# A change to a kernel

A Trainium2 kernel in raw Bass. Each change is traced through the code before it is run; then its result is given, and at the end why.

## The inputs

From the reference program:

~~~python
D_MODEL = 1024
BATCH = 1
SEQ = 1024
DEPTH = 2
DEC_BATCH = 8
DEC_SEQ = 8
PAST_LEN = 8192
PAGE_SIZE = 128
N_EVEN = (DEPTH + 1) // 2
N_ODD = DEPTH // 2
HEAD_DIM = 64
SB_HEADS = 8
SB_WIDTH = SB_HEADS * HEAD_DIM
SB_BLOCK = 128
SSM_WIDTH = D_MODEL // 2
SSM_GROUP = 16
SSM_GROUPS = SSM_WIDTH // SSM_GROUP
SSM_STATE = 64
DIL_PATTERNS = ((128, 1), (512, 4), (2048, 16))
DIL_HEADS = 4
DIL_WIDTH = DIL_HEADS * HEAD_DIM
DIL_BLOCK = 128
ML_HEADS = 4
ML_HEAD_DIM = 128
ML_WIDTH = ML_HEADS * ML_HEAD_DIM
ML_CHUNK = 64
D_FF = 4 * D_MODEL
ROPE_THETA = 10000.0
LN_EPS = 1e-5
DN_ALPHA = (2 * DEPTH) ** 0.25
DN_BETA = (8 * DEPTH) ** -0.25
EVEN_IN = 3 * SB_WIDTH + SSM_WIDTH
EVEN_OUT = SB_WIDTH + SSM_WIDTH
ODD_IN = 3 * len(DIL_PATTERNS) * DIL_WIDTH + 4 * ML_WIDTH + 2 * ML_HEADS
ODD_OUT = DIL_WIDTH + ML_WIDTH
kernel_name = "hybrid_sb_s5_dilated_mlstm_step"
~~~

The reference program's inputs, by name, type and shape:

~~~text
x_prompt: float32 [1, 1024, 1024]
x_sample: float32 [8, 8, 1024]
cache_sb_kv: float32 [1, 640, 128, 2, 8, 64]
state_ssm: float32 [1, 8, 2, 32, 64]
cache_dil0_kv: float32 [1, 8, 128, 2, 4, 64]
cache_dil1_kv: float32 [1, 8, 512, 2, 4, 64]
cache_dil2_kv: float32 [1, 8, 2048, 2, 4, 64]
state_mlstm_c: float32 [1, 8, 4, 128, 128]
state_mlstm_n: float32 [1, 8, 4, 128]
state_mlstm_m: float32 [1, 8, 4]
page_table: int32 [8, 64]
w_in_even: float32 [1, 1024, 2048]
w_out_even: float32 [1, 1024, 1024]
sb_bias: float32 [1, 8]
ssm_lambda_re: float32 [1, 32, 64]
ssm_lambda_im: float32 [1, 32, 64]
ssm_log_dt: float32 [1, 32]
ssm_b_re: float32 [1, 32, 64, 16]
ssm_b_im: float32 [1, 32, 64, 16]
ssm_c_re: float32 [1, 32, 16, 64]
ssm_c_im: float32 [1, 32, 16, 64]
ssm_d: float32 [1, 32, 16]
ssm_w_glu: float32 [1, 512, 512]
w_in_odd: float32 [1, 1024, 4360]
w_out_odd: float32 [1, 768, 1024]
mlstm_b_if: float32 [1, 2, 4]
ln_mix_g: float32 [2, 1024]
ln_mix_b: float32 [2, 1024]
ln_ffn_g: float32 [2, 1024]
ln_ffn_b: float32 [2, 1024]
ffn_w1: float32 [2, 1024, 4096]
ffn_w2: float32 [2, 4096, 1024]
~~~

## The kernel

This version passes the check below. Parts that the changes do not touch are left out, as marked.

~~~python
from contextlib import ExitStack
import numpy as np
import concourse.bass as bass
import concourse.mybir as mybir
F32 = mybir.dt.float32
I32 = mybir.dt.int32
F32R = mybir.dt.float32r
ALU = mybir.AluOpType
ACT = mybir.ActivationFunctionType
AX = mybir.AxisListType
P = 128
SEQ = 1024
# ... lines 13 to 93 left out
def turn_and_project(K, T, xH, xL, qT_at, uT_at):
    nc, io = K.nc, K.io
    w_in = io["w_in_even"][0].rearrange("(k p) n -> p k n", p=P)
    RING, PIECES, NB = 4, 4, 6
    PK = KD // PIECES
    with ExitStack() as ctx:
# ... lines 100 to 146 left out
        def low_tile(v, t):
            r = rows_of(t)
            for h in range(2):
                f, cols = slice(4 * h, 4 * h + 4), slice(t * P, t * P + r)
                v.wait_ge(x_high, 2 * t + h + 1)
                v.tensor_tensor(xL[:, f, cols], turn_b[h][:, :, 0:r], xH[:, f, cols].bitcast(F32), ALU.subtract).then_inc(x_low, 1)
# ... lines 153 to 278 left out
def stick_prompt(K, T, I, space):
# ... lines 280 to 284 left out
    with ExitStack() as ctx:
# ... lines 286 to 301 left out
        with nc.Block() as block:
# ... lines 303 to 404 left out
            def _(a):
                def shares(k):
# ... lines 407 to 409 left out
                    for hh in range(2):
# ... lines 411 to 413 left out
                        ins = a.activation(l[:, u % LS, n0:n1], zp[k % 2][hh][:, 0:n1 - n0], ACT.Sigmoid, bias=less[:, h:h + 1], scale=-HD ** -0.5)
                        if n1 == ke:
                            ins.then_inc(left, 1)
                    for hh in range(2):
# ... lines 418 to 420 left out
                        a.activation(z[u % ZS][:, n0:n1], zp[k % 2][hh][:, 0:n1 - n0], ACT.Sigmoid, bias=bias[:, h:h + 1], scale=HD ** -0.5).then_inc(read, 1)
# ... lines 422 to 492 left out
def stick_sample(K, T, I, factors):
    nc, io = K.nc, K.io
    with ExitStack() as ctx:
# ... lines 496 to 511 left out
        S = {n: K.sem("ss_" + n) for n in (
            "set", "qbd", "zn", "dve", "wn", "wnt", "wntc", "pvn", "newacc", "k_turned", "logits",
            "share", "kept", "summed", "weights", "w_turned", "wT_ready", "pv_done", "om", "sel", "out", "znc", "nkept", "nsh")}
# ... lines 515 to 517 left out
        with nc.Block() as block:
# ... lines 519 to 696 left out
            def _(a):
# ... lines 698 to 703 left out
                def shares(g):
# ... lines 705 to 707 left out
                    a.activation(l[:, g % 3, 0:2 * PAGE], zb[g % 2][:, 0:2 * PAGE], ACT.Sigmoid, bias=less[:, :], scale=-HD ** -0.5).then_inc(S["kept"], 1)
                    if g >= 2:
                        a.wait_ge(S["weights"], g - 1)
                    a.activation(z[:, g % 2, :], zb[g % 2][:, 0:2 * PAGE], ACT.Sigmoid, bias=bias[:, :], scale=HD ** -0.5).then_inc(S["share"], 1)
# ... lines 712 to 720 left out
                a.activation(flat(ln_[:, :, :]), flat(zn[:, :, :]), ACT.Sigmoid, bias=less[:, :], scale=-HD ** -0.5).then_inc(S["nkept"], 1)
                a.wait_ge(S["nkept"], 1)
                a.activation(flat(zn[:, :, :]), flat(zn[:, :, :]), ACT.Sigmoid, bias=bias[:, :], scale=HD ** -0.5).then_inc(S["nsh"], 1)
# ... lines 724 to 735 left out
SG, SC, SS = 32, 16, 64
SJ = SG * SS // P
# ... lines 738 to 744 left out
LC = DS
# ... lines 746 to 769 left out
class SpaceFactors:
    def __init__(self, K, I, ctx):
        self.K, self.I = K, I
# ... lines 773 to 782 left out
    def scalar(self, a):
# ... lines 784 to 789 left out
        a.activation(m8, lrdt, ACT.Exp, scale=float(LC)).then_inc(self.mag_set, 1)
# ... lines 791 to 795 left out
    def vector(self, v):
# ... lines 797 to 860 left out
        while m < LC:
            er, ei = pw[:, 0, 1:m + 1, :], pw[:, 1, 1:m + 1, :]
            lr_, li_ = (pw[:, r, m:m + 1, :].to_broadcast([P, m, SJ]) for r in range(2))
            parts = [small[:, n * 4 * SJ:n * 4 * SJ + m * SJ].rearrange("p (t j) -> p t j", j=SJ) for n in range(4)]
            for part, x, y in zip(parts, (er, ei, er, ei), (lr_, li_, li_, lr_)):
# ... lines 866 to 874 left out
        while m < NCH:
            nj = min(SJ, QUARTER * NCH // m)
            for j in range(0, SJ, nj):
                js = slice(j, j + nj)
                er, ei = E[:, 0, js, 0:m], E[:, 1, js, 0:m]
                lr_, li_ = (E[:, r, js, m - 1:m].to_broadcast([P, nj, m]) for r in range(2))
                ta, tb_ = (q[:, 0:nj * m].rearrange("p (j m) -> p j m", j=nj) for q in (ea, eb))
                beside(v.tensor_tensor(ta, er, lr_, ALU.mult))
# ... lines 883 to 885 left out
                beside(v.tensor_tensor(ta, er, li_, ALU.mult))
# ... lines 887 to 890 left out
def state_space(K, T, I, F):
# ... lines 892 to 894 left out
    with ExitStack() as ctx:
# ... lines 896 to 910 left out
        W = LC * SJ * SC
# ... lines 912 to 919 left out
        S = {n: K.sem("s5_" + n) for n in ("h0ld", "cld", "padz", "kz", "caz", "own", "wr", "wi",
                                           "cturn", "cS", "hturn", "h0", "wturn", "bT", "kd", "KT", "xd", "xc", "cat", "ca",
                                           "rin", "pin", "scan", "pback", "Hset", "Hn", "yd", "yc", "lastr", "fin", "fturn", "osem", "sto")}
        pw, bb, m8, E = F.pw, F.bb, F.m8, F.E
        halves = [(SS * a, slice(SC * a, SC * a + SC)) for a in range(2)]
        with nc.Block() as block:
# ... lines 926 to 950 left out
            def _(a):
                def clear(dst, sem):
                    zero = K.ident[:, 0:1].to_broadcast([P, dst.shape[1]])
                    a.activation(dst, zero, ACT.Copy, scale=0.0).then_inc(sem, 1)
# ... lines 955 to 957 left out
                for r in range(2):
                    a.wait_ge(S["cturn"], r + 1)
                    for lo, cols in halves:
                        src = tb[r][lo:lo + SS, :].rearrange("p (j c) -> p j c", c=2 * SC)[:, :, cols]
                        for dst in (cS[lo:lo + SS, r], cpad[lo:lo + SS, r, :, cols]):
                            a.activation(dst, src, ACT.Copy, scale=1.0 if r == 0 else -1.0).then_inc(S["cS"], 1)
# ... lines 964 to 966 left out
                a.activation(h0[:, 1], src[:, 1], ACT.Copy, scale=-1.0).then_inc(S["h0"], 1)
# ... lines 968 to 985 left out
            def _(v):
# ... lines 987 to 996 left out
                for r, (x, y, op, sem) in enumerate(((0, 1, ALU.subtract, S["wr"]), (1, 0, ALU.add, S["wi"]))):
                    beside(v.tensor_tensor(wide(wa), ap(0), ba(x), ALU.mult))
                    tt(wide(wb_), ap(1), ba(y), ALU.mult)
                    for lo, cols in halves:
                        step(v.tensor_tensor(pad[lo:lo + SS, r, :, :, cols], wide(wa)[lo:lo + SS], wide(wb_)[lo:lo + SS], op))
                    v.sem_inc(sem, 1)
                def output_weights():
# ... lines 1004 to 1008 left out
                    for r, op in enumerate((ALU.add, ALU.subtract)):
                        beside(v.tensor_tensor(wide(ca), cc(0), ap1(r), ALU.mult))
                        tt(wide(cb), cc(1), ap1(1 - r), ALU.mult)
                        for lo, cols in halves:
                            beside(v.tensor_tensor(CA[lo:lo + SS, r, :, :, cols], wide(ca)[lo:lo + SS], wide(cb)[lo:lo + SS], op))
# ... lines 1014 to 1017 left out
                def forward(q):
                    js = slice(QUARTER * q, QUARTER * (q + 1))
                    er, ei = E[:, 0, js, :], E[:, 1, js, :]
# ... lines 1021 to 1025 left out
                    beside(v.tensor_tensor(quarter(pa), xr, er, ALU.mult))
# ... lines 1027 to 1029 left out
                    beside(v.tensor_tensor(quarter(gi_), xi, er, ALU.mult))
# ... lines 1031 to 1040 left out
                def back(q):
                    js = slice(QUARTER * q, QUARTER * (q + 1))
                    er, ei = E[:, 0, js, :], E[:, 1, js, :]
                    gr_, gi_ = (quarter(G[q % 2][:, r, :]) for r in range(2))
                    beside(v.tensor_tensor(quarter(pa), gr_, er, ALU.mult))
# ... lines 1046 to 1050 left out
                    tt(quarter(pb), gi_, er, ALU.mult)
# ... lines 1052 to 1179 left out
def gate_and_project(K, T, ahead):
# ... lines 1181 to 1183 left out
    with ExitStack() as ctx:
# ... lines 1185 to 1192 left out
        with nc.Block() as block:
# ... lines 1194 to 1221 left out
            def _(a):
                for s in range(NG):
                    a.wait_ge(cubic, s + 1)
                    c = sq[:, :, tokens(s)]
                    a.activation(c, c, ACT.Sigmoid, scale=float(GELU_A * GELU_B)).then_inc(sig, 1)
# ... lines 1227 to 1243 left out
def project_and_norm(K, tag, weights, kt, residual, gain, bias, high_part, low, ahead, given=None, high_w=None):
    nc, io = K.nc, K.io
    LAG = 2
    with ExitStack() as ctx:
# ... lines 1248 to 1260 left out
        with nc.Block() as block:
# ... lines 1262 to 1329 left out
            def _(v):
                step = Chain(v, steps)
                def add(t):
# ... lines 1333 to 1339 left out
                    for c in range(2):
                        cols = slice(c * 512, (c + 1) * 512)
                        v.wait_ge(done, 2 * t + c + 1)
                        v.scalar_tensor_tensor(K.x[0:r, t, cols], K.x[0:r, t, cols], ALPHA, out_b[(2 * t + c) % 4][0:r, :],
                                               ALU.mult, ALU.add).then_inc(added, 1)
                        v.wait_ge(added, 2 * t + c + 1)
                        v.bn_stats(stats[0:r, t, c, :], K.x[0:r, t, cols]).then_inc(steps, 1)
# ... lines 1347 to 1361 left out
                def split_low(t):
                    r = rows_of(t)
                    for h in range(2):
                        v.wait_ge(high, 2 * t + h + 1)
                        f, cols = slice(4 * h, 4 * h + 4), slice(t * P, t * P + r)
                        v.tensor_tensor(low[:, f, cols], turn_b[(2 * t + h) % 4][:, :, 0:r], high_part[:, f, cols].bitcast(F32),
# ... lines 1368 to 1437 left out
def unit_of_up(pe, bank, u, w_high, w_low, xH, xL):
    (n0, nn), fs = THIRDS[u // KF], slice(u % KF * P, (u % KF + 1) * P)
    for k in range(KD):
        x_high, x_low = xH[:, k, n0:n0 + nn], xL[:, k, n0:n0 + nn]
        for n, (w, x) in enumerate(((w_high, x_high), (w_high, x_low), (w_low, x_high))):
            mm = pe.matmul(bank[:, 0:nn], w[:, k, fs], x, start=(k == 0 and n == 0), stop=(k == KD - 1 and n == 2))
    return mm
def feed_forward(K, tag, layer, xH, xL, first_w1, gain, bias, rows, ahead=None):
# ... lines 1446 to 1448 left out
    UP, DOWN = KF * 3, 2 * TT
    flat = lambda ap: ap.rearrange("p a b -> p (a b)")
    HSLOTS = 3
    with ExitStack() as ctx:
# ... lines 1453 to 1468 left out
        dn_b = [ctx.enter_context(nc.psum_tensor(f"{tag}_d{i}", [P, 512], F32)) for i in range(4)]
# ... lines 1470 to 1496 left out
        with nc.Block() as block:
# ... lines 1498 to 1535 left out
            def _(pe):
# ... lines 1537 to 1550 left out
                def go_down(i, c):
# ... lines 1552 to 1554 left out
                    for u in range(DOWN):
                        ts, cs = slice(u // 2 * P, (u // 2 + 1) * P), slice(u % 2 * 512, (u % 2 + 1) * 512)
                        pe.wait_ge(added, count(i, c, DOWN, u + 1))
                        bank = dn_b[(c * DOWN + u) % 4]
                        if u < DOWN - 2:
                            mm = products(bank[:, :], [((hh[:, s, k, ts], hl[:, s, k, ts]), (w2h[:, k, cs], w2l[:, k, cs])) for k in range(KF)])
                        else:
                            for n, (k, w) in enumerate((k, w) for k in range(KF) for w in (w2h, w2l)):
                                mm = pe.matmul(bank[:, :], hh[:, s, k, ts], w[:, k, cs], start=(n == 0), stop=(n == 2 * KF - 1))
                        mm.then_inc(down, 1)
                def part_of_sum(u, s):
                    high_w, low_w = ((w2h, w2l), (last_w2h, last_w2l))[s]
                    ts, cs = slice(u // 2 * P, (u // 2 + 1) * P), slice(u % 2 * 512, (u % 2 + 1) * 512)
                    bank = dn_b[u % 4]
                    if u >= DOWN - 2 and s == 0:
                        pe.matmul(bank[0:NSMP, :], K.ident[NSMP:P, NSMP:P], K.x[NSMP:P, TT - 1, cs], start=True, stop=False)
                    for k in range(KF):
                        if u < DOWN - 2:
                            out, high, low = bank[:, :], hh[:, s, k, ts], hl[:, s, k, ts]
                        else:
                            out, high, low = bank[0:NSMP, :], hh[:, s, k, SEQ:NT], hh[:, s, k, NT:NTP]
# ... lines 1576 to 1614 left out
            def _(a):
# ... lines 1616 to 1651 left out
                def keep_turned(t):
                    r = rows_of(t)
                    for q in range(2 if t < LATE else 1):
                        n = 2 * t + q
                        a.wait_ge(turned, n + 1)
                        for f in range(4):
                            k = 4 * q + f
                            ins = a.activation(turned_to(t, k), up_b[n % 4][:, f * P:f * P + r], ACT.Identity,
                                               bias=gcol[:, 1, k:k + 1], scale=gcol[:, 0, k:k + 1])
# ... lines 1661 to 1663 left out
                for t in range(TT + LAG):
                    if t < TT:
# ... lines 1666 to 1669 left out
                        a.activation(K.x[0:r, t, :], K.x[0:r, t, :], ACT.Identity, bias=shift[0:r, t:t + 1],
                                     scale=rstd[0:r, t:t + 1]).then_inc(normed, 1)
# ... lines 1672 to 1776 left out
DILH = 4
# ... lines 1778 to 1941 left out
def dilated_both(K, G, g, weights, ahead):
# ... lines 1943 to 1949 left out
    before = [tile_tokens(g - 1, t).start >= tile_step(g - 1) for t in range(NTL)]
    with ExitStack() as ctx:
# ... lines 1952 to 1959 left out
        z, pT = sb("z", [P, 2, DILH, 2 * P]), sb("pT", [P, 2, DILH, 2 * P])
# ... lines 1961 to 1968 left out
        mask_ld, logits, z_ready, m_ready, exps, probs, lse_ready, w_turned, pT_ready, out_done, o_copied, l_turned, l_copied, dv, lg = (
            K.sem(tag + n) for n in ("mld", "lgt", "z", "m", "e", "p", "lse", "t", "pT", "o", "oc", "lt", "lc", "dv", "lg"))
# ... lines 1971 to 1988 left out
        with nc.Block() as block:
# ... lines 1990 to 2006 left out
            def _(pe):
# ... lines 2008 to 2059 left out
                def values(u):
# ... lines 2061 to 2063 left out
                    for h in range(DILH):
                        lo = HD * (h % 2)
                        for kb in kbs:
                            mm = pe.matmul(o_b[lo:lo + HD, h // 2, :], pvd[:, u - 1 + kb, h * HD:(h + 1) * HD],
                                           pT[:, u % 2, slot(h), kb * P:(kb + 1) * P], start=(kb == kbs[0]), stop=(kb == 1))
# ... lines 2069 to 2086 left out
            def _(v):
# ... lines 2088 to 2110 left out
                def scale(u):
# ... lines 2112 to 2132 left out
                for t in range(TT):
# ... lines 2134 to 2138 left out
                    if t < NTL:
                        scale(t)
# ... lines 2141 to 2158 left out
            def _(a):
# ... lines 2160 to 2177 left out
                def keep_weights(u, half):
# ... lines 2179 to 2182 left out
                    a.activation(pT[:, u % 2, 2 * half:2 * half + 2, lo:], pt_b[:, :, lo:], ACT.Copy).then_inc(pT_ready, 1)
# ... lines 2184 to 2216 left out
def keys_of_third(pe, bank, w, at, xT, n):
    n0, nn = THIRDS[n]
    for k in range(KD):
        mm = pe.matmul(bank[:, 0:nn], w[:, k, at:at + P], xT[:, k, n0:n0 + nn], start=(k == 0), stop=(k == KD - 1))
    return mm
DECAYED = 3 + 1 + 3 + 1 + 2 + 3
def last_prompt_and_rows(K, G, weights, next_weights, first_keys):
# ... lines 2224 to 2226 left out
    NTL, ZN = SEQ // P, 3
# ... lines 2228 to 2230 left out
    Mrow, cols, wold = G["Mrow"], G["cols"], G["wold"]
    with ExitStack() as ctx:
        sb = lambda name, shape: ctx.enter_context(nc.sbuf_tensor(tag + name, shape, F32))
        ps = lambda name, shape: ctx.enter_context(nc.psum_tensor(f"{tag}ps_{name}", shape, F32))
        z, pT = sb("z", [P, ZN, DILH, 2 * P]), sb("pT", [P, 2, DILH, 2 * P])
# ... lines 2236 to 2240 left out
        mask_ld, logits, z_ready, m_ready, exps, probs, lse_ready, w_turned, pT_ready, out_done, o_copied, l_turned, l_copied, own, lg = (
            K.sem(tag + n) for n in ("mld", "lgt", "z", "m", "e", "p", "lse", "t", "pT", "o", "oc", "lt", "lc", "dv", "lg"))
# ... lines 2243 to 2249 left out
        gs, before, end_m, ends, one, m_out, wo = (row(n, [MH, NSMP]) for n in ("gs", "bf", "em", "ends", "one", "mo", "wo"))
# ... lines 2251 to 2258 left out
        with nc.Block() as block:
# ... lines 2260 to 2279 left out
            def _(pe):
# ... lines 2281 to 2302 left out
                def values(u):
# ... lines 2304 to 2306 left out
                    for h in range(DILH):
                        lo = HD * (h % 2)
                        for kb in kbs:
                            mm = pe.matmul(o_b[lo:lo + HD, h // 2, :], vd[:, u - 1 + kb, h * HD:(h + 1) * HD],
                                           pT[:, u % 2, slot(h), kb * P:(kb + 1) * P], start=(kb == kbs[0]), stop=(kb == 1))
# ... lines 2312 to 2352 left out
            def _(v):
# ... lines 2354 to 2366 left out
                def scale(u):
# ... lines 2368 to 2415 left out
                def keep_columns():
                    v.wait_ge(pe_s, 4)
                    for b in range(3):
                        nt = min(4, TT - 4 * b)
                        for t in range(nt):
                            r = rows_of(4 * b + t)
                            step(v.tensor_copy(cols[0:r, 4 * b + t, :, :],
                                               banks[b][0:r, t * P:(t + 1) * P].rearrange("p (q r) -> p q r", r=32)[:, :, 0:MH]))
                    step(v.tensor_copy(wold[:, :, :], banks[3][:, 0:MH * NE].rearrange("p (h n) -> p h n", h=MH)))
# ... lines 2425 to 2430 left out
                for t in range(NTL + 1):
                    if t < NTL:
                        centre(t)
                    if t >= 1:
                        scale(t - 1)
# ... lines 2436 to 2439 left out
            def _(a):
                load_exp_and_ln(nc)
                def keep_weights(u, half):
# ... lines 2443 to 2446 left out
                    a.activation(pT[:, u % 2, 2 * half:2 * half + 2, lo:], pt_b[:, :, lo:], ACT.Copy).then_inc(pT_ready, 1)
# ... lines 2448 to 2452 left out
                def row_exponents():
# ... lines 2454 to 2456 left out
                    a.activation(R[64:64 + MH, :], l[:, :], ACT.Exp, scale=-1.0).then_inc(ac, 1)
# ... lines 2458 to 2601 left out
MH, MD = 4, 128
# ... lines 2603 to 2607 left out
def mlstm_project(K, G, first_slab):
    nc, io = K.nc, K.io
    w_in = io["w_in_odd"][0].rearrange("(k p) n -> p k n", p=P)
    mqT, mkT, kn, ve, og = G["mqT"], G["mkT"], G["kn"], G["ve"], G["og"]
# ... lines 2612 to 2639 left out
    with ExitStack() as ctx:
# ... lines 2641 to 2644 left out
        s_bank = [ctx.enter_context(nc.psum_tensor(f"mp_s{i}", [P, 512], F32)) for i in range(4)]
# ... lines 2646 to 2658 left out
        pT = [[pT0[:, 0:4], pT0[:, 4:8]], [pT1[0][:, :, :, :], pT1[1][:, :, :, :]], [pT2[:, 0:4], pT2[:, 4:8]]]
# ... lines 2660 to 2666 left out
        n_b = [s_bank[1 + i][0:NSMP, 0:2 * NSMP].rearrange("p (a k) -> p a k", a=2) for i in range(2)]
# ... lines 2668 to 2671 left out
        q_out, mask_ld, mult, red, pv = (K.sem("mp_" + n) for n in ("qo", "mk", "mu", "red", "pv"))
# ... lines 2673 to 2677 left out
        with nc.Block() as block:
            @block.sync
            def _(sp):
                def keys(n):
                    g, b = divmod(n, DB)
# ... lines 2683 to 2705 left out
            def _(p):
                p.memset(ve[:, :, :, MD:MD + 1], 1.0).then_inc(ones, 1)
                p.wait_ge(ones, 1)
                for half in range(2):
                    p.memset(pT[1][half].rearrange("p b c r -> p (b c r)"), 0.0).then_inc(zeroed, 1)
                p.wait_ge(zeroed, 2)
                for n in range(NKV):
                    g, b = divmod(n, DB)
# ... lines 2714 to 2722 left out
            def _(pe):
# ... lines 2724 to 2747 left out
                def scores(g):
# ... lines 2749 to 2753 left out
                    for h in range(DILH):
                        lo = HD * (h % 2)
                        pe.matmul(n_b[h % 2][:, h // 2, :], qk[lo:lo + HD, h // 2, :], qk[lo:lo + HD, 2 + h // 2, :], start=True, stop=True)
# ... lines 2757 to 2778 left out
                def values(g, pair):
# ... lines 2780 to 2782 left out
                    for c in range(C):
                        for n in (first, first + 1):
                            b = n % DB
                            lo = QUAD * (b % 4)
                            mm = pe.matmul(o_b[lo:lo + QUAD, b // 4, :], pT[g][b // 4][:, b % 4, c, :], vc[:, n % 2, c * DW:(c + 1) * DW],
# ... lines 2788 to 2801 left out
                for i in range(len(units)):
# ... lines 2803 to 2812 left out
                    if i in value_units:
                        values(*divmod(value_units.index(i), DB // 2))
            @block.scalar
            def _(a):
                load_exp_and_ln(nc)
                def copy(i):
# ... lines 2819 to 2822 left out
                    if kind in ("k", "q"):
                        dst = mkT if kind == "k" else mqT
                        a.activation(dst[:, f, n[0]:n[0] + n[1]], b[:, 0:n[1]], ACT.Copy).then_inc(copied, 1)
                    elif kind == "v":
                        a.activation(ve[0:r, f, 2 * half:2 * half + 2, 0:MD], b[0:r, 0:MSLAB].rearrange("p (h d) -> p h d", h=2),
                                     ACT.Copy).then_inc(copied, 1)
                    elif kind == "kn":
                        a.activation(kn[0:r, f, :], b[0:r, :], ACT.Copy, scale=MD ** -0.5).then_inc(copied, 1)
# ... lines 2831 to 2842 left out
                def keep_probabilities(g):
# ... lines 2844 to 2848 left out
                    for h in range(DILH):
                        for half in range(2):
                            src = pT_b[:, slot(h), QUAD * half:QUAD * (half + 1)].rearrange("p (b i) -> p b i", b=4)
                            if C == 1:
                                a.activation(pT[g][half][:, :, 0, DS * h:DS * (h + 1)], src, ACT.Copy)
                            else:
                                dst = pT[g][half].rearrange("p b c r -> p b (c r)")
# ... lines 2856 to 2867 left out
                def load_values(pair):
                    for n in (2 * pair, 2 * pair + 1):
                        g, b = divmod(n, DB)
# ... lines 2871 to 2893 left out
            def _(v):
# ... lines 2895 to 2898 left out
                def reduce(n):
                    g, b = divmod(n, DB)
# ... lines 2901 to 2903 left out
                def centre(g):
# ... lines 2905 to 2907 left out
                    for half in range(2):
                        step(v.scalar_tensor_tensor(z[:, 2 * half:2 * half + 2, P:NK], n_b[half], HD ** -0.5,
# ... lines 2910 to 2913 left out
                    v.tensor_tensor(z[:, :, :], z[:, :, :], wide(m[:, :], NK), ALU.subtract).then_inc(centred, 1)
                def scale(g):
                    v.wait_ge(exps, g + 1)
                    step(v.reciprocal(rl[:, :], l[:, :]))
                    v.tensor_tensor(z[:, :, :], z[:, :, :], wide(rl[:, :], NK), ALU.mult).then_inc(scaled, 1)
                def log_sum(g):
                    v.wait_ge(logs, g + 1)
                    if g >= 1:
                        v.wait_ge(l_turned, g)
                    v.tensor_tensor(lse[:, :], l[:, :], m[:, :], ALU.add).then_inc(lse_set, 1)
                    v.wait_ge(lse_set, g + 1)
                def mask_heads(g):
                    v.wait_ge(pv, DB // 2 * (g + 1))
                    if g == 0:
                        v.wait_ge(rows_ld, 16 * 8)
                    else:
                        v.wait_ge(gathered, g)
                    v.tensor_tensor(om[:, :, :], o_b, hm[:, :].unsqueeze(1).to_broadcast([P, 2, DW]), ALU.mult).then_inc(masked, 1)
                def finish(g):
                    v.wait_ge(gathered, g + 1)
                    v.wait_ge(new_kept, g + 1)
                    v.tensor_tensor(G["oTs"][g][:, :, :], on[:, :, :], oT_b, ALU.add).then_inc(fin, 1)
                for w in range(4):
                    for b in range(DB):
                        n = DB * w + b
                        if w >= 2 and b == 0:
                            mask_heads(w - 2)
                        if w >= 1 and b == 1:
                            centre(w - 1)
                        if w >= 2 and b == 2:
                            finish(w - 2)
                        if w >= 1 and b == 3:
                            scale(w - 1)
                        if w >= 1 and b == 4:
                            log_sum(w - 1)
                        if n < NKV:
                            reduce(n)
                mask_heads(2)
                finish(2)
def mlstm_states(K, G, ahead):
    nc, io = K.nc, K.io
    mqT, mkT, kn, ve, og, Mrow, cols, wold = (G[n] for n in ("mqT", "mkT", "kn", "ve", "og", "Mrow", "cols", "wold"))
    units = [(c, h) for c in range(NCK) for h in range(MH)]
    NU = len(units)
    W, L, RING = MD + 1, TT - 1, 4
    STEPS = NU + 5
# ... lines 2960 to 2966 stand in the diff
        CT, mask, Mall = sb("CT", [P, MH, W]), sb("mask", [P, P]), sb("Mall", [P, RING, MH, P])
        e, pT, kw, hg = (sb(n, [P, 2, P]) for n in ("e", "pT", "kw", "hg"))
        nm, den = sb("nm", [P, 2, W]), sb("den", [P, 2, 2])
        kept_at = G["rows_at"] + 4 * 2 * DB * P
        cs, ns, sns = (nc.alloc_sbuf_tensor_at(name, shape, F32, offset=kept_at + 4 * at) for name, shape, at in (
            ("mc_cs", [P, MH, P], 0), ("mc_ns", [MH, P], MH * P), ("ms_ns", [DB * MH, P], (MH + 1) * P)))
        rows = lambda name, shape: ctx.enter_context(nc.sbuf_tensor("ms_" + name, shape, F32))
        sCT = rows("CT", [P, 2, DB, W])
        craw = nc.alloc_sbuf_tensor_at("ms_craw", [P, 2, DB, P], F32, offset=K.xT_at + 4 * 6 * NT)
        scs = nc.alloc_sbuf_tensor_at("ms_cs", [P, 2, DB, P], F32, offset=G["rows_at"])
        nraw, nT, nTo = rows("nraw", [DB * MH, P]), rows("nT", [P, DB, MH]), rows("nTo", [P, DB, MH])
        selh, smask, bmask = rows("selh", [MH, MH, P]), rows("mask", [NSMP, NSMP]), rows("bmask", [NSMP, DB])
# ... lines 2979 to 2985 stand in the diff
        sv_b = sn_b[0:NSMP, 2 * NSMP:2 * NSMP + 2 * W].rearrange("p (a k) -> p a k", a=2)
        sh_b = sn_b[:, 2 * NSMP + 2 * W:3 * NSMP + 2 * W]
        nTo_b = sn_b[0:DB * MH, 2 * NSMP:2 * NSMP + P]
        ld, sc, ex, er, pr, nd, hr, ht, hc, kwr, ud, cu, dv, fin, c_done, c0 = (
            K.sem("mc_" + n) for n in ("ld", "sc", "ex", "er", "pr", "nd", "hr", "ht", "hc", "kw", "ud", "cu", "dv", "fin", "cd", "c0"))
        sto = K.late_sem("mc_sto", 48)
        n_scaled, masked, dil_kept, m_ld = K.sem("mc_nsc"), K.sem("mc_masked"), K.sem("mc_dk"), [K.sem(f"mc_m{c}") for c in range(RING)]
        s_ld, tin, cin, s_sc, ms_, s_ex, s_pr, s_nd, ur, s_hr, s_ht, s_hc, pre, to, co, s_sto, nin, kr, pd = (
            K.sem("ms_" + n) for n in ("ld", "tin", "cin", "sc", "ms", "ex", "pr", "nd", "ur", "hr", "ht", "hc", "pre",
                                       "to", "co", "sto", "nin", "kr", "pd"))
        qz, wsr, nTr, nk, nTd = (K.sem("ms_" + n) for n in ("qz", "wsr", "nTr", "nk", "nTd"))
        cl, st = [K.sem("ms_cl0"), K.sem("ms_cl1")], [K.late_sem(f"ms_st{i}", 32) for i in range(2)]
        with nc.Block() as block:
            @block.sync
            def _(sp):
                def running(c):
                    if c >= RING:
                        sp.wait_ge(ex, MH * (c - RING + 1))
                    sp.dma_start(Mall[:, c % RING], G["Mrow_kept"][:, c * P:(c + 1) * P].partition_broadcast(P)).then_inc(m_ld[c % RING], 16)
                def state(h):
                    if h >= 2:
                        sp.wait_ge(tin, 2 * (h - 1))
                    sp.dma_start(craw[:, h % 2], io["state_mlstm_c"][0, :, h].rearrange("b v k -> v b k")).then_inc(cl[h % 2], 16)
# ... lines 3009 to 3016 stand in the diff
                sp.dma_start(bmask[:, :], io["c_bmask"]).then_inc(s_ld, 16)
                running(1)
                state(0)
                running(2)
                running(3)
                state(1)
                sp.wait_ge(dil_kept, 1)
                ahead.start(sp)
                running(4)
                running(5)
                state(2)
                keep(0)
                running(6)
                running(7)
                state(3)
                for h in range(1, MH):
                    keep(h)
                sp.wait_ge(fin, 2)
                sp.dma_start(io["mlstm_c_prompt"][0, 0].rearrange("h v k -> v h k"), cs[:, :, :]).then_inc(sto, 16)
                sp.dma_start(io["mlstm_n_prompt"][0, 0], ns[:, :]).then_inc(sto, 16)
                sp.wait_ge(s_sto, 1)
                sp.dma_start(io["mlstm_n_sample"][0].rearrange("b h k -> (b h) k"), sns[:, :]).then_inc(sto, 16)
            @block.tensor
            def _(pe):
                def scores(u):
                    c, h = units[u]
                    t = slice(c * P, (c + 1) * P)
                    if u >= 1:
                        pe.wait_ge(pr, u)
                    pe.matmul(s_b[:, 0, :], mkT[:, h, t], mqT[:, h, t], start=True, stop=True).then_inc(sc, 1)
# ... lines 3047 to 3065 stand in the diff
                        pe.wait_ge(hc, u)
                    pe.transpose(h_b[:, :], hg[:, u % 2, :], K.ident[:, :]).then_inc(ht, 1)
                def sample_scores(h):
                    if h == 0:
                        pe.wait_ge(s_ld, 64)
                        pe.transpose(sh_b[:, 0:DB * MH], nraw[:, :], K.ident[0:DB * MH, 0:DB * MH]).then_inc(nin, 1)
                        pe.wait_ge(nTr, 1)
                    else:
                        pe.wait_ge(s_hc, h)
                    pe.matmul(ss_b[:, 0, :], mkT[:, h, SEQ:NT], mqT[:, h, SEQ:NT], start=True, stop=True)
                    pe.matmul(ss_b[:, 1, :], selh[:, h, 0:NSMP], Mrow[:, SEQ:NT], start=True, stop=True).then_inc(s_sc, 1)
                def state_in(h, q):
                    if q == 1:
                        pe.wait_ge(cin, 3 * h + 1)
                    else:
                        pe.wait_ge(cl[h % 2], 16 * (h // 2 + 1))
                        if h >= 1:
                            pe.wait_ge(co, 2 * h)
                    for b in range(4):
                        mm = pe.transpose(t_b[:, b, :], craw[:, h % 2, 4 * q + b, :], K.ident[:, :])
                    mm.then_inc(tin, 1)
                def sample_values(h):
                    pe.wait_ge(cin, 3 * h + 3)
                    pe.wait_ge(pre, h + 1)
                    pe.wait_ge(s_pr, h + 1)
                    for b in range(DB):
                        pe.matmul(sv_b[:, 1, :], qm[:, b, :], sCT[:, h % 2, b, :], start=(b == 0), stop=(b == DB - 1))
                    pe.matmul(sv_b[:, 0, :], spT[:, :], ve[0:NSMP, L, h, :], start=True, stop=True).then_inc(s_nd, 1)
                def new_states(h, i):
                    b0, b1 = GROUPS[i]
                    if i == 0:
                        pe.wait_ge(kr, h + 1)
                        if h >= 1:
                            pe.wait_ge(ur, 3 * h)
                    if i == 2:
                        pe.wait_ge(ur, 3 * h + 1)
                    for b in range(b0, b1):
                        mm = pe.matmul(su_b[i % 2][:, b - b0, :], kwm[:, b, :], ve[0:NSMP, L, h, :], start=True, stop=True)
                    mm.then_inc(pd, 1)
                def sample_turn(h):
                    pe.wait_ge(s_hr, h + 1)
                    pe.transpose(sh_b[:, 0:NSMP], shg[:, :], K.ident[0:NSMP, 0:NSMP]).then_inc(s_ht, 1)
                def state_out(h, q):
                    if q == 1:
                        pe.wait_ge(co, 2 * h + 1)
                    else:
# ... lines 3112 to 3138 left out
                pe.wait_ge(cu, NU)
                for h in range(MH):
                    mm = pe.transpose(s_b[:, h, :], CT[:, h, 0:MD], K.ident[:, :])
                mm.then_inc(c_done, 1)
                pe.wait_ge(hc, NU)
                pe.transpose(h_b[0:MH, :], CT[:, :, MD:W].rearrange("p a b -> p (a b)"), K.ident[:, :]).then_inc(c_done, 1)
# ... lines 3145 to 3148 left out
            def _(p):
                def add_mask(c):
                    p.wait_ge(m_ld[c % RING], 16 * (c // RING + 1))
                    p.tensor_tensor(Mall[:, c % RING], Mall[:, c % RING], mask[:, :].unsqueeze(1).to_broadcast([P, MH, P]), ALU.add).then_inc(masked, 1)
                def place_queries(h):
                    if h >= 1:
                        p.wait_ge(s_nd, h)
                    for b in range(DB):
                        ins = p.tensor_copy(qm[:, b, b * DS:(b + 1) * DS], mqT[:, h, SEQ + b * DS:SEQ + (b + 1) * DS])
                    ins.then_inc(pre, 1)
                def place_keys(h):
                    if h >= 1:
                        p.wait_ge(pd, 3 * h)
                    p.tensor_tensor(wsm[:, :], bmask[:, :], cols[0:NSMP, L, 3, h:h + 1].to_broadcast([NSMP, DB]), ALU.mult).then_inc(wsr, 1)
                    p.wait_ge(wsr, h + 1)
                    p.tensor_tensor(kwm[:, :, :], kn[0:NSMP, L, h * MD:(h + 1) * MD].unsqueeze(1).to_broadcast([NSMP, DB, P]),
                                    wsm[:, :].unsqueeze(2).to_broadcast([NSMP, DB, P]), ALU.mult).then_inc(kr, 1)
                p.memset(qm[:, :, :].rearrange("p a b -> p (a b)"), 0.0).then_inc(qz, 1)
                p.wait_ge(ld, 16)
                add_mask(0)
                p.tensor_copy(K.xT[:, 0:2, :], G["cT"][:, :, :]).then_inc(dil_kept, 1)
                add_mask(1)
                p.wait_ge(qz, 1)
                p.wait_ge(s_ld, 64)
                for u in range(2, NU):
                    c, h = units[u]
                    if h == 1 and 2 <= c + 1 < NCK:
                        add_mask(c + 1)
                    if sample_at(u, 2) is not None:
                        place_queries(sample_at(u, 2))
                    if sample_at(u, 4) is not None:
                        place_keys(sample_at(u, 4))
                p.wait_ge(dil_kept, 1)
                p.wait_ge(masked, NCK)
            @block.vector
            def _(v):
                step = Chain(v, dv)
                v.memset(CT[:, :, :].rearrange("p a b -> p (a b)"), 0.0).then_inc(c0, 1)
                def weights(u):
                    v.wait_ge(ex, u + 1)
                    v.wait_ge(sc, u + 1)
                    if u >= 2:
                        v.wait_ge(nd, u - 1)
                    v.scalar_tensor_tensor(pT[:, u % 2, :], s_b[:, 0, :], MD ** -0.5, e[:, u % 2, :], ALU.mult, ALU.mult).then_inc(pr, 1)
                def outputs(u):
                    c, h = units[u]
# ... lines 3195 to 3205 stand in the diff
                    step(v.reciprocal(f, d))
                    if u >= 2:
                        v.wait_ge(ht, u - 1)
                    v.scalar_tensor_tensor(hg[:, u % 2, :], n[:, 0:MD], f, og[:, c, h * MD:(h + 1) * MD], ALU.mult, ALU.mult).then_inc(hr, 1)
                def sample_exponents(h):
                    if h == 0:
                        v.wait_ge(s_ld, 64)
                    v.wait_ge(s_sc, h + 1)
                    v.tensor_tensor(se[:, :], ss_b[:, 1, :], smask[:, :], ALU.add).then_inc(ms_, 1)
                def sample_weights(h):
                    v.wait_ge(s_ex, h + 1)
                    if h >= 1:
                        v.wait_ge(s_nd, h)
                    v.scalar_tensor_tensor(spT[:, :], ss_b[:, 0, :], MD ** -0.5, se[:, :], ALU.mult, ALU.mult).then_inc(s_pr, 1)
                def sample_outputs(h):
                    v.wait_ge(s_nd, h + 1)
                    step(v.tensor_scalar(snm[:, :], sv_b[:, 1, :], cols[0:NSMP, L, 1, h:h + 1], None, ALU.mult))
                    step(v.tensor_tensor(snm[:, :], snm[:, :], sv_b[:, 0, :], ALU.add))
                    d, f = sden[:, 0:1], sden[:, 1:2]
                    step(v.scalar_tensor_tensor(d, snm[:, MD:W], -1.0, snm[:, MD:W], ALU.mult, ALU.max))
                    step(v.tensor_tensor(d, d, cols[0:NSMP, L, 2, h:h + 1], ALU.max))
                    step(v.reciprocal(f, d))
                    if h >= 1:
                        v.wait_ge(s_ht, h)
                    v.scalar_tensor_tensor(shg[:, :], snm[:, 0:MD], f, og[0:NSMP, L, h * MD:(h + 1) * MD], ALU.mult, ALU.mult).then_inc(s_hr, 1)
                def decay(h):
                    c = sCT[:, h % 2, :, :]
                    step(v.tensor_tensor(c, c, wold[:, h, NCK:NE].unsqueeze(2).to_broadcast([P, DB, W]), ALU.mult))
                def add_states(h, i):
                    b0, b1 = GROUPS[i]
                    v.wait_ge(pd, 3 * h + i + 1)
                    v.tensor_tensor(sCT[:, h % 2, b0:b1, :], sCT[:, h % 2, b0:b1, :], su_b[i % 2][:, 0:b1 - b0, :], ALU.add).then_inc(ur, 1)
                def keep_sums(h):
                    v.wait_ge(ur, 3 * h + 3)
                    v.tensor_copy(nTo[:, :, h:h + 1], sCT[:, h % 2, :, MD:W]).then_inc(nk, 1)
                for s in range(STEPS):
                    if 2 <= s < NU + 2:
                        outputs(s - 2)
                    if s < NU:
                        weights(s)
                    if sample_at(s, 8) is not None:
                        add_states(sample_at(s, 8), 1)
                        add_states(sample_at(s, 8), 2)
                        keep_sums(sample_at(s, 8))
                    if sample_at(s, 1) is not None:
                        sample_exponents(sample_at(s, 1))
                    if sample_at(s, 3) is not None:
                        sample_weights(sample_at(s, 3))
                    if sample_at(s, 6) is not None:
                        sample_outputs(sample_at(s, 6))
                    if sample_at(s, 7) is not None:
                        decay(sample_at(s, 7))
                        add_states(sample_at(s, 7), 0)
                v.wait_ge(nk, MH)
                v.sem_inc(nTd, 1)
                v.wait_ge(c_done, 2)
                v.tensor_copy(cs[:, :, :], s_b[:, :, :]).then_inc(fin, 1)
                v.tensor_copy(ns[:, :], h_b[0:MH, :]).then_inc(fin, 1)
            @block.scalar
            def _(a):
                def state_in(h, q):
                    if h >= 2 and q == 0:
                        a.wait_ge(to, 2 * (h - 1))
                        a.wait_ge(nk, h - 1)
                    a.wait_ge(tin, 2 * h + q + 1)
                    a.activation(sCT[:, h % 2, 4 * q:4 * q + 4, 0:MD], t_b[:, :, :], ACT.Copy).then_inc(cin, 1)
                    if q == 1:
                        a.activation(sCT[:, h % 2, :, MD:W], nT[:, :, h:h + 1], ACT.Copy).then_inc(cin, 1)
                def sample_exponents(h):
                    a.wait_ge(ms_, h + 1)
                    a.activation(se[:, :], se[:, :], ACT.Exp, bias=cols[0:NSMP, L, 0, h:h + 1], scale=-1.0).then_inc(s_ex, 1)
                def keep_sample(h):
                    a.wait_ge(s_ht, h + 1)
                    a.activation(K.xT[:, 2 + h, SEQ:NT], sh_b[:, 0:NSMP], ACT.Copy).then_inc(s_hc, 1)
                def state_out(h, q):
                    if h >= 2 and q == 0:
                        a.wait_ge(st[h % 2], 16 * (h // 2))
                    a.wait_ge(to, 2 * h + q + 1)
                    a.activation(scs[:, h % 2, 4 * q:4 * q + 4, :], t_b[:, :, :], ACT.Copy).then_inc(co, 1)
                for s in range(STEPS):
                    if s < NU:
                        c, h = units[s]
                        a.wait_ge(masked, c + 1)
                        if s >= 2:
                            a.wait_ge(pr, s - 1)
                        a.activation(e[:, s % 2, :], Mall[:, c % RING, h, :], ACT.Exp, bias=cols[:, c, 0, h:h + 1], scale=-1.0).then_inc(ex, 1)
# ... lines 3292 to 3298 stand in the diff
                    if sample_at(s, 8) is not None:
                        keep_sample(sample_at(s, 8))
                    if sample_at(s, 2) is not None:
                        sample_exponents(sample_at(s, 2))
                    for q in range(2):
                        if sample_at(s, 10 + q) is not None:
                            state_out(sample_at(s, 10 + q), q)
                        if sample_at(s, 4 + q) is not None:
                            state_in(sample_at(s, 4 + q), q)
                    if 1 <= s <= NU:
                        u = s - 1
                        c, h = units[u]
# ... lines 3311 to 3317 stand in the diff
                        a.wait_ge(ht, u + 1)
                        a.activation(K.xT[:, 2 + h, c * P:(c + 1) * P], h_b[:, :], ACT.Copy).then_inc(hc, 1)
                a.wait_ge(nin, 2)
                a.activation(sns[:, :], nTo_b, ACT.Copy).then_inc(s_sto, 1)
def program(nc, io):
    with ExitStack() as ctx:
        K = Kernel(nc, io, ctx)
        with ExitStack() as even:
            uT = even.enter_context(nc.sbuf_tensor("uT", [P, 4, NT], F32, side="right"))
            uT_at = nc._sbuf_addr_for_side("right")
            space = SpaceInputs(K, even)
            sample = even.enter_context(ExitStack())
            inputs = SampleInputs(K, sample)
            with ExitStack() as attn:
                T = {"uT": uT}
                T["qTs"] = sample.enter_context(nc.sbuf_tensor("qTs", [P, 4, NSMP], F32, side="right"))
                T["kTs"] = sample.enter_context(nc.sbuf_tensor("kTs", [P, 4, NSMP], F32, side="right"))
                T["vs"] = sample.enter_context(nc.sbuf_tensor("vs", [NSMP, 512], F32, side="right"))
                T["qT"] = attn.enter_context(nc.sbuf_tensor("qT", [P, 4, NT], F32, side="right"))
                qT_at = nc._sbuf_addr_for_side("right")
                T["kT"] = attn.enter_context(nc.sbuf_tensor("kT", [P, 4, NT], F32, side="right"))
                T["v"] = attn.enter_context(nc.sbuf_tensor("v_sb", [P, TT, 512], F32, side="right"))
                with ExitStack() as split:
                    parts = [split.enter_context(nc.sbuf_tensor(n, [P, KD, NTP], F32R)) for n in ("xHe", "xLe")]
                    turn_and_project(K, T, *parts, qT_at, uT_at)
                K.new_x("x", ctx)
                layer = ctx.enter_context(ExitStack())
                K.new_xT("xT0", layer)
                stick_prompt(K, T, inputs, space)
            with ExitStack() as made:
                factors = SpaceFactors(K, space, made)
                stick_sample(K, T, inputs, factors)
                sample.close()
                K.next_stage()
                state_space(K, T, space, factors)
            weights = Ahead(K, "po0_w", [P, 8, D], io["w_out_even"][0].rearrange("(k p) n -> p k n", p=P))
            po0_at = nc._sbuf_addr_for_side("right")
            gate_and_project(K, T, weights)
            ffn = ctx.enter_context(ExitStack())
            high, low = K.high_xT("xH0"), ffn.enter_context(nc.sbuf_tensor("xL0", [P, KD, NT], F32R))
            w1 = first_w1(K, 0)
            with nc.sbuf_tensor("po0_wh1", [P, 4, D], F32R) as second:
                high_w = HighWeights(po0_at, nc.alloc_sbuf_tensor_at("po0_wh0", [P, 4, D], F32R, offset=uT_at), second)
                project_and_norm(K, "po0", weights, 8, K.x_given, io["ln_mix_g"][0], io["ln_mix_b"][0], high[:, :, :], low[:, :, :], w1, high_w=high_w)
            weights.close()
        x_spill = [nc.dram_tensor(f"x_spill{t}", (rows_of(t), D), F32, kind="Internal").ap() for t in range(TT)]
# ... lines 3364 to 3376 left out
        G["Mrow"], G["cols"], G["wold"] = (kept.enter_context(nc.sbuf_tensor(n, shape, F32)) for n, shape in (
            ("Mrow", [MH, NT]), ("cols", [P, TT, 4, MH]), ("wold", [P, MH, NE])))
        G["Mrow_kept"] = nc.dram_tensor("Mrow_kept", (MH, SEQ), F32, kind="Internal").ap()
        with ExitStack() as dil:
# ... lines 3381 to 3409 left out
            G["mqT"] = nc.alloc_sbuf_tensor_at("mqT", [P, MH, NT], F32, offset=K.x_at)
# ... lines 3411 to 3417 left out
        with ExitStack() as ml:
            sb = lambda name, shape: ml.enter_context(nc.sbuf_tensor(name, shape, F32))
            G["ve"] = sb("ve", [P, TT, MH, MD + 1])
# ... lines 3421 to 3549 left out
~~~

## The check

Each version is built for the chip and then run in the instruction-level simulator with its race detector on. The run must end, and the outputs must be finite and agree with the reference within bounds. A version can fail by a data race, a semaphore race, a deadlock, NaN or inf, wrong values, a read of memory that it has not written, or a refusal by the build. The simulator fills memory that was never written with NaN and refuses most reads of bytes that still belong to an earlier tile.

## Change 1, to the kernel above

~~~diff
--- before.py
+++ after.py
@@ -2960,7 +2960,7 @@
     PER = NU // MH
     GROUPS = [(0, 3), (3, 6), (6, 8)]
     def sample_at(s, j):
-        h, off = divmod(s - j, PER)
+        h, off = divmod(s - 1 - j, PER)
         return h if off == 0 and 0 <= h < MH else None
     with ExitStack() as ctx:
         sb = lambda name, shape: ctx.enter_context(nc.sbuf_tensor("mc_" + name, shape, F32))
@@ -2979,7 +2979,8 @@
         qm, kwm, wsm = rows("qm", [P, DB, NSMP]), rows("kwm", [NSMP, DB, P]), rows("wsm", [NSMP, DB])
         se, spT, shg, snm, sden = rows("e", [NSMP, NSMP]), rows("pT", [NSMP, NSMP]), rows("hg", [NSMP, P]), rows("nm", [NSMP, W]), rows("den", [NSMP, 2])
         bank = lambda name, shape: ctx.enter_context(nc.psum_tensor(name, shape, F32))
-        s_b, n_b, u_b, h_b = bank("mc_s", [P, MH, P]), bank("mc_n", [P, 2, W]), bank("mc_u", [P, W]), bank("mc_h", [P, P])
+        s_b, h_b = bank("mc_s", [P, MH, P]), bank("mc_h", [P, P])
+        nu_b = [bank(f"mc_nu{i}", [P, 3, W]) for i in range(2)]
         t_b, sn_b = bank("ms_t", [P, 4, P]), bank("ms_sn", [P, 512])
         su_b = [bank(f"ms_u{i}", [P, 3, W]) for i in range(2)]
         ss_b = sn_b[0:NSMP, 0:2 * NSMP].rearrange("p (a k) -> p a k", a=2)
@@ -3009,8 +3010,8 @@
                 def keep(h):
                     sp.wait_ge(co, 2 * (h + 1))
                     sp.dma_start(io["mlstm_c_sample"][0, :, h].rearrange("b v k -> v b k"), scs[:, h % 2]).then_inc(st[h % 2], 16)
+                running(0)
                 sp.dma_start(mask[:, :], io["c_mlmask"]).then_inc(ld, 16)
-                running(0)
                 sp.dma_start(nraw[:, :], io["state_mlstm_n"][0].rearrange("b h k -> (b h) k")).then_inc(s_ld, 16)
                 sp.dma_start(selh[:, :, :], io["c_selh"]).then_inc(s_ld, 16)
                 sp.dma_start(smask[:, :], io["c_mlmask_s"]).then_inc(s_ld, 16)
@@ -3047,19 +3048,19 @@
                 def values(u):
                     c, h = units[u]
                     t = slice(c * P, (c + 1) * P)
-                    if u >= 1:
-                        pe.wait_ge(er, u)
-                    else:
+                    if u >= 2:
+                        pe.wait_ge(er, u - 1)
+                        pe.wait_ge(cu, u - 1)
+                    if u == 0:
                         pe.wait_ge(c0, 1)
                     if u >= MH:
                         pe.wait_ge(cu, u - MH + 1)
-                    pe.matmul(n_b[:, 1, :], mqT[:, h, t], CT[:, h, :], start=True, stop=True)
+                    b = nu_b[u % 2]
+                    pe.matmul(b[:, 1, :], mqT[:, h, t], CT[:, h, :], start=True, stop=True)
+                    pe.wait_ge(kwr, u + 1)
+                    pe.matmul(b[:, 2, :], kw[:, u % 2, :], ve[:, c, h, :], start=True, stop=True).then_inc(ud, 1)
                     pe.wait_ge(pr, u + 1)
-                    pe.matmul(n_b[:, 0, :], pT[:, u % 2, :], ve[:, c, h, :], start=True, stop=True).then_inc(nd, 1)
-                    pe.wait_ge(kwr, u + 1)
-                    if u >= 1:
-                        pe.wait_ge(cu, u)
-                    pe.matmul(u_b[:, :], kw[:, u % 2, :], ve[:, c, h, :], start=True, stop=True).then_inc(ud, 1)
+                    pe.matmul(b[:, 0, :], pT[:, u % 2, :], ve[:, c, h, :], start=True, stop=True).then_inc(nd, 1)
                 def turn(u):
                     pe.wait_ge(hr, u + 1)
                     if u >= 1:
@@ -3195,11 +3196,11 @@
                     n = nm[:, u % 2, :]
                     v.wait_ge(nd, u + 1)
                     v.wait_ge(n_scaled, u + 1)
-                    v.tensor_tensor(n, n, n_b[:, 0, :], ALU.add).then_inc(er, 1)
+                    v.tensor_tensor(n, n, nu_b[u % 2][:, 0, :], ALU.add).then_inc(er, 1)
                     v.wait_ge(er, u + 1)
                     v.wait_ge(ud, u + 1)
                     v.wait_ge(c0, 1)
-                    v.scalar_tensor_tensor(CT[:, h, :], CT[:, h, :], wold[:, h, c:c + 1], u_b[:, :], ALU.mult, ALU.add).then_inc(cu, 1)
+                    v.scalar_tensor_tensor(CT[:, h, :], CT[:, h, :], wold[:, h, c:c + 1], nu_b[u % 2][:, 2, :], ALU.mult, ALU.add).then_inc(cu, 1)
                     d, f = den[:, u % 2, 0:1], den[:, u % 2, 1:2]
                     step(v.scalar_tensor_tensor(d, n[:, MD:W], -1.0, n[:, MD:W], ALU.mult, ALU.max))
                     step(v.tensor_tensor(d, d, cols[:, c, 2, h:h + 1], ALU.max))
@@ -3292,7 +3293,7 @@
                         if s >= 2:
                             a.wait_ge(ud, s - 1)
                         a.activation(kw[:, s % 2, :], kn[:, c, h * MD:(h + 1) * MD], ACT.Copy, scale=cols[:, c, 3, h:h + 1]).then_inc(kwr, 1)
-                    if s == 0:
+                    if s == 1:
                         a.wait_ge(nin, 1)
                         a.activation(nT[:, :, :].rearrange("p b h -> p (b h)"), sh_b[:, 0:DB * MH], ACT.Copy).then_inc(nTr, 1)
                         a.wait_ge(nTr, 1)
@@ -3311,7 +3312,7 @@
                         a.wait_ge(nd, u + 1)
                         if u >= 2:
                             a.wait_ge(hr, u - 1)
-                        a.activation(nm[:, u % 2, :], n_b[:, 1, :], ACT.Copy, scale=cols[:, c, 1, h:h + 1]).then_inc(n_scaled, 1)
+                        a.activation(nm[:, u % 2, :], nu_b[u % 2][:, 1, :], ACT.Copy, scale=cols[:, c, 1, h:h + 1]).then_inc(n_scaled, 1)
                     if 3 <= s < NU + 3:
                         u = s - 3
                         c, h = units[u]
~~~

### Trace

1. Hunks in order.
 - `sample_at`: offset `s - 1 - j`, so every sample stage moves one step later.
 - PSUM: `n_b` and `u_b` go; `nu_b[0..1]`, each `[P, 3, W]`, arrive.
 - SP: `running(0)` is issued before the `mask` load.
 - PE `values`: waits become `er >= u-1` and `cu >= u-1` from u=2. Order is now slot 1, slot 2 (`ud`), slot 0 (`nd`).
 - DVE `outputs`: reads slots 0 and 2 of `nu_b[u % 2]`.
 - ACT: the `nT` copy moves to s == 1, and `n_scaled` reads slot 1.

2. PSUM space. W = 129, so `[P,3,W]` is 3·129·4 = 1548 bytes, under 2048. Before there were s, n, u, h, t, sn, u0, u1: eight tensors. After there are s, h, nu0, nu1, t, sn, u0, u1: eight again. The passing `su_b` has the same `[P,3,W]` shape. A bank each fits the 8 banks.

3. Does the second or third matmul in a bank spoil the first? The Trainium skill's PSUM page says `first_mm` clears the bits of the bank, not the data. Each of the three is a complete group (`start=True, stop=True`) in its own columns, and nothing accumulates later. The data stay.

4. Can PE write bank u%2 while someone still reads it from u-2? Readers of u-2 are ACT (slot 1, `n_scaled`), DVE slot 0 (`er`) and DVE slot 2 (`cu`). At u=2 PE waits `er >= 1` and `cu >= 1`. DVE's er(0) stood behind `v.wait_ge(n_scaled, 1)`, so ACT's read is finished too. At u=17: er >= 16 and cu >= 16, that is u=15 done. At u=31: 30 and 30, u=29 done. At u=0 and u=1 the two banks are fresh in this block. Ordered by both waits.

5. Collisions within one u. `ud` now fires before the slot 0 matmul. If DVE or ACT read on `ud` alone, they would meet PE in the same bank. DVE first runs `v.wait_ge(nd, u + 1)`, and ACT `a.wait_ge(nd, u + 1)`. `nd` sits on the last of three matmuls, and matmuls complete in program order. ACT against DVE: DVE waits `n_scaled >= u+1` before slot 0, and reads slot 2 after that. ACT's next read uses the other bank; its read of this bank, at u+2, needs nd(u+2), which PE issues after cu(u). No overlap.

6. What else hung on the old `er >= u` and `cu >= u`? The CT read at u needs cu(u-4): u=4 waits `cu >= 1`, u=31 waits `cu >= 28`, both printed under `if u >= MH`. For u=1, `c0` was waited at u=0 on the same engine. DVE's CT write at u follows nd(u), hence PE's read. pT reuse: `weights(u)` waits `nd >= u-1`, and slot 0 of u-2 carries exactly that. kw reuse: ACT waits `ud >= s-1`, on the very matmul that reads kw of s-2. nm reuse waits `hr >= u-1`. Each buffer keeps its own wait.

7. Deadlock from `kwr` now standing before `pr`? At ACT step s, e(s) waits `pr >= s-1`, and kw(s) waits `ud >= s-1`, meaning values(s-2). values(s-2) needs kwr(s-2), pr(s-2), er(s-4) and cu(s-4). The last two need n_scaled(s-4), issued at ACT step s-3. All lie earlier on ACT. DVE step s needs nd(s-2) and n_scaled(s-2), the latter at ACT step s-1, where the `n_scaled` read itself waits for nd(s-2) and hr(s-4), behind that step's e and kw waits. No cycle.

8. The `nT` copy at s == 1. ACT issues ex and kwr for s=0 and s=1 before `a.wait_ge(nin, 1)`. PE's `sample_scores(0)` supplies nin; its step number is in lines left out. With offset 0 it falls at step 1. Of what hangs on ACT, PE can need before it at most pr(0), kwr(0), or pr(1), all obtainable from what ACT has already issued. First reader of nT is `state_in(0, 1)` at ACT s = 6, after the copy. `sh_b` is guarded by `nTr` before PE writes `ss_b`.

9. End of the loops. NU = 32, PER = 8, STEPS = 37, so s runs 0..36. Stage j of h=3 falls at 25 + j. ACT's last is j=11, s=36: inside, with none to spare. DVE j=8 is s=33. Pool loops to 31: j=2 gives 27, j=4 gives 29. PE's stages are left out; `state_out` must feed ACT's j = 10 and 11, and a PE stage of j=12 would now be lost, but no printed line shows one.

10. Pool order. add_mask(c+1) is at u=4c+1, and place_keys(h) is now at u=8h+5, behind a mask in the same trip. At u=21 add_mask(6) comes ahead of place_keys(2). It needs running(6), which SP issues after state(2) (tin >= 2), keep(0) (co >= 2, ACT s=12) and ex >= 12. None of these needs place_keys(2). At u=13 add_mask(4) needs running(4): ex >= 4. At u=5 add_mask(2) needs running(2), which SP has issued without an ex wait. place_queries(1) at u=11 waits s_nd >= 1 from sample 0, well before ACT asks for masked 5 at s=16. Pool keeps moving.

11. SP swap: Pool waits both `ld >= 16` and `m_ld[0] >= 16` before `add_mask(0)`, on separate semaphores. Either completion order serves.

12. Operands: each DVE instruction has one PSUM tensor input, ACT reads PSUM into SBUF, PE writes fp32. All legal. Semaphores `er`, `cu`, `ud`, `nd` keep one producer each.

13. Shared sample banks: `sn_b`, `t_b` and `su_b` share no bank with `nu_b`, and their waits count by h, not by s. A uniform shift leaves those orders as they were.

14. Weighing. The riskiest new access is PE's slot write into `nu_b[u % 2]` while u-2 may be in use. `pe.wait_ge(er, u - 1)` with `pe.wait_ge(cu, u - 1)` closes it. The remaining doubt is a PE stage in unseen lines past j=11. The forecast is a pass.

Verdict before the run: it passes the check (chance of passing: 88 in 100).

### Result

The version passed the check. It also gave the right result on a Trainium2 chip.

## Why change 1 passed

A near version failed with a data race:

~~~text
PsumBankConflict: PSUM bank conflict (core 0): Activation READ(mc_nu1) and the earlier PE WRITE(mc_nu1) both use PSUM bank 3, partitions 0-31, and nothing orders them: the earlier instruction is PE instruction #15418 and engine Activation is only synchronized with PE instructions through #15417.
Prior Instruction I-32460 :  PE Matmult wait:S[mc_kw]>=2 out=[dt.float32@mc_nu1_set+258:[[387, 128], [1, 129]]] in=[dt.float32@ve_set+129:[[4644, 128], [1, 129]], dt.float32@mc_kw_set+128:[[256, 128], [1, 128]]] start_tensor_calc=True stop_tensor_calc=True tile_size=(128, 128) tile_position=(0, 0)  update:S[mc_ud]++1
[cut]
~~~

From that version to this one:

~~~diff
--- before.py
+++ after.py
@@ -3051,15 +3051,15 @@
                     if u >= 2:
                         pe.wait_ge(er, u - 1)
+                        pe.wait_ge(cu, u - 1)
                     if u == 0:
                         pe.wait_ge(c0, 1)
                     if u >= MH:
                         pe.wait_ge(cu, u - MH + 1)
-                    pe.matmul(nu_b[u % 2][:, 1, :], mqT[:, h, t], CT[:, h, :], start=True, stop=True)
+                    b = nu_b[u % 2]
+                    pe.matmul(b[:, 1, :], mqT[:, h, t], CT[:, h, :], start=True, stop=True)
+                    pe.wait_ge(kwr, u + 1)
+                    pe.matmul(b[:, 2, :], kw[:, u % 2, :], ve[:, c, h, :], start=True, stop=True).then_inc(ud, 1)
                     pe.wait_ge(pr, u + 1)
-                    pe.matmul(nu_b[u % 2][:, 0, :], pT[:, u % 2, :], ve[:, c, h, :], start=True, stop=True).then_inc(nd, 1)
-                    pe.wait_ge(kwr, u + 1)
-                    if u >= 2:
-                        pe.wait_ge(cu, u - 1)
-                    pe.matmul(nu_b[u % 2][:, 2, :], kw[:, u % 2, :], ve[:, c, h, :], start=True, stop=True).then_inc(ud, 1)
+                    pe.matmul(b[:, 0, :], pT[:, u % 2, :], ve[:, c, h, :], start=True, stop=True).then_inc(nd, 1)
                 def turn(u):
                     pe.wait_ge(hr, u + 1)
~~~

The riskiest spot is the shared bank: `nu_b[u % 2]` now holds the state product, the values product and the update product, so a reader released by one matmul can meet another matmul of the same `values(u)`. Of the semaphores that these matmuls raise, ACT's `n_scaled` read and DVE's `er` add both wait only for `nd >= u + 1`; DVE also waits for ACT's `n_scaled`. In this version `.then_inc(nd, 1)` sits on the last of the three matmuls, the one into `b[:, 0, :]`. Matmuls complete in program order, as the Trainium skill's TensorE page states, so `nd` covers slots 1 and 2 as well.

The near version put `nd` on the slot 0 matmul and issued the slot 2 matmul (`ud`) after it. The message names that pair: the PE write at `mc_nu1_set+258`, which is slot 2 (2·129), updating `mc_ud`, against ACT's read of `mc_nu1`, with ACT synchronized only through the PE instruction before it.

Across units, `pe.wait_ge(er, u - 1)` and `pe.wait_ge(cu, u - 1)` now stand before the first write into the bank. `er` follows `n_scaled`, so all three readers of u-2 are done. The rule, from the PSUM page, is that two engines must be kept apart by bank and quadrant, not by address.

The trace in hindsight. The forecast was right. Step 5 decided it: it asks what `ud` firing first would expose and closes it with `nd` on the last matmul; step 4 closes reuse from u-2. One detail of step 10 is too wide: `place_keys(h)` at u=8h+5 stands behind a mask in the same trip only for h=0 to 2, since at u=29 c + 1 is 8 and fails `c + 1 < NCK`. The conclusion of step 10 stands. Recounted: 3·129·4 = 1548 bytes, eight banks, STEPS = 37 with ACT's last sample stage at s=36, and add_mask(c+1) at u=4c+1. Steps 8 and 9 rested on left-out PE lines: where `sample_scores(0)` falls, and whether a stage past j=11 exists. The pass settles that nothing needed is lost or deadlocked in the run.

To carry over. When matmul outputs with separate semaphores are merged into one PSUM bank and quadrant, check that each reader is ordered against every matmul written there, not only the one whose columns it reads: either its wait covers that matmul, or that matmul waits for the reader.
